# A change to a kernel

A Trainium2 kernel in Tile for eight cores. Each change is traced through the code before it is run; then its result is given, and at the end why.

## The inputs

From the reference program:

~~~python
D_MODEL = 1024
BATCH = 1
SEQ = 1024
DEPTH = 2
N_HEADS = 16
N_KV_HEADS = 4
HEAD_DIM = 64
GROUP = N_HEADS // N_KV_HEADS
ATTN_WIDTH = N_HEADS * HEAD_DIM
KV_WIDTH = N_KV_HEADS * HEAD_DIM
WINDOW = 128
BLOCK = 128
ATTN_IN = 2 * ATTN_WIDTH + 2 * KV_WIDTH
POOL_WIDTH = D_MODEL
POOL_WINDOWS = (2, 4, 8, 16)
N_POOL_GROUPS = len(POOL_WINDOWS)
POOL_GC = POOL_WIDTH // N_POOL_GROUPS
POOL_IN = 2 * POOL_WIDTH
N_MIXERS = 2
N_A = (DEPTH + 1) // 2
N_B = DEPTH // 2
EPS = 1e-6
DEPTH_2 = 1
GRID_W = 64
N_META = 16
NA_HEADS = 8
NA_HEAD_DIM = 64
NA_WIDTH = NA_HEADS * NA_HEAD_DIM
NA_WIN_H = 8
NA_WIN_W = 16
HG_HEADS = 4
HG_DK = 128
HG_DV = 128
HG_KDIM = HG_HEADS * HG_DK
HG_VDIM = HG_HEADS * HG_DV
HG_CHUNK = 16
D_FF = 4 * D_MODEL
IN_SPLIT = (NA_WIDTH, NA_WIDTH, NA_WIDTH,
            HG_KDIM, HG_KDIM, HG_KDIM, HG_VDIM, HG_VDIM,
            D_MODEL, D_MODEL)
IN_COLS = sum(IN_SPLIT)
_drawn_inputs = setup_float32
def setup_float32(seed=0):
    out = dict(first_inputs(seed))
    for name, value in second_inputs(seed + 1).items():
        if name != "x":
            out[name + "_2"] = value
    return out
def setup_float32(seed=0):
    import zlib
    import numpy as np
    out = dict(_drawn_inputs(seed))
    spreads = {}
    factors = {'attn_sinks': 8.0, 'hg_norm_2': 3.246, 'na_rpb_2': 8.0, 'hg_lb_logits_2': 3.477}
    for name, (base, spread) in spreads.items():
        noise = np.random.default_rng([zlib.crc32(name.encode()), seed]).standard_normal(out[name].shape)
        drawn = base * np.exp(spread * noise) if base else spread * noise
        out[name] = __import__('jax').numpy.asarray(drawn.astype(out[name].dtype))
    for name, factor in factors.items():
        out[name] = (out[name] * factor).astype(out[name].dtype)
    return out
def setup_inputs():
    return {k: jnp.asarray(v).astype(jnp.bfloat16) for k, v in setup_float32(0).items()}
~~~

## The kernel

This version passes the check below. Parts that the changes do not touch are left out, as marked.

~~~python
import ml_dtypes
import numpy as np
import concourse.bass as bass
import concourse.tile as tile
from concourse import mybir
from concourse.kernels.custom_comms.mesh import (
    tile_mesh_allgather_device,
    tile_mesh_alltoall_device,
)
BF = mybir.dt.bfloat16
F32 = mybir.dt.float32
U16 = mybir.dt.uint16
# ... lines 13 to 21 left out
LEVELS = (1, 2, 4, 8, 16, 32, 64)
def input_shard_spec():
    return {}
def _consts():
# ... lines 26 to 40 left out
        for gi, w in enumerate((2, 4, 8, 16)):
# ... lines 42 to 52 left out
    for hh in range(2):
        for cv in range(3):
            g, w0 = ((0, 0), (1, 8), (3, 32))[cv]
            for rl in range(8):
                for cl in range(16):
                    r, cc = 8 * hh + rl, 16 * g + cl
                    rs, cs = min(max(r - 4, 0), 8), min(max(cc - 8, 0), 48)
# ... lines 60 to 69 left out
        same = (i // (2 * h)) == (j // (2 * h))
# ... lines 71 to 75 left out
def kernel(tc, ins, outs):
    nc = tc.nc
    v, s, pe, gp, sy = nc.vector, nc.scalar, nc.tensor, nc.gpsimd, nc.sync
    C = {k: nc.inline_tensor(a, name="cst_" + k) for k, a in _consts().items()}
    pid = nc.partition_id()
    lo, hi = slice(0, 64), slice(64, 128)
    import contextlib
    with contextlib.ExitStack() as ctx:
        P = lambda name, bufs: ctx.enter_context(tc.sbuf_pool(name=name, bufs=bufs))
# ... lines 85 to 87 left out
        sp = P("small", 3)
# ... lines 89 to 93 left out
        def mm_bank():
            return psum.tile([128, 512], F32, name="mm", tag="mm")
        def tr_bank():
            return psumt.tile([128, 1024], BF, name="tr", tag="tr")
        def t2(name, shape=(128, 8, 128), dt=BF):
            return ap.tile(list(shape), dt, name=name, tag="t2", bufs=T2)
        def t4(name, shape=(128, 1024), dt=F32):
            return ap.tile(list(shape), dt, name=name, tag="t4", bufs=T4)
        def wtile():
            return wp.tile([128, 8, 512], BF, name="w", tag="w")
        def kpn(src, p=128):
            return src.rearrange("(k p) n -> p k n", p=p)
        def wload(src, c0, n=512):
# ... lines 107 to 111 left out
        sy.dma_start(out=x_own[:], in_=X[bass.ds(pid * 128, 128), :])
        sy.dma_start(out=x_prev[:], in_=X[bass.ds(((pid + 7) % 8) * 128, 128), :])
        ident = cp.tile([128, 128], BF, name="ident")
# ... lines 115 to 126 left out
        gp.memset(mhalf[:], -0.5)
        CT = dpool.tile([3, 16, 23, 32], BF, name="CT")
        def row_load(i, vec):
            n = 4 if i == 5 else 8
            sy.dma_start(out=rows[8 * i : 8 * i + n], in_=vec.rearrange("(k p) -> k p", p=128))
        W1 = ins["attn_w_in"][0]
        W2 = ins["pool_w_in"][0]
        WI = ins["w_in_2"][0]
        w_kv = wload(W1, 1024)
        sink = cp.tile([128, 16], BF, name="sink")
        sy.dma_start(out=sink[:], in_=ins["attn_sinks"][0:1, :].partition_broadcast(128).rearrange("p o n -> p (o n)"))
        w_q = [wload(W1, 0), wload(W1, 512)]
        row_load(2, ins["pool_scale"][0])
        row_load(3, ins["norm_mix_2"][0])
        w_z = [wload(W1, 1536), wload(W1, 2048)]
        row_load(4, ins["norm_mlp_2"][0])
        row_load(5, ins["hg_norm_2"][0])
        w_o1 = [wload(ins["attn_w_out"][0], 0), wload(ins["attn_w_out"][0], 512)]
        bands = cp.tile([128, 4, 128], BF, name="bands")
        sy.dma_start(out=bands[:], in_=C["bands"][bass.ds(pid, 1)].rearrange("o p g n -> (o p) g n"))
# ... lines 147 to 152 stand in the diff
        fg = cp.tile([128, 1024], BF, name="fg")
        sy.dma_start(out=fg[:], in_=ins["final_g"][:].partition_broadcast(128))
        w_o2 = [wload(ins["pool_w_out"][0], 0), wload(ins["pool_w_out"][0], 512)]
        nab = cp.tile([128, 6, 384], BF, name="nab")
        def bias_rows(hh):
            for rl in range(8):
                d0 = 4 + rl - 4 * hh
                gp.dma_start(
                    out=nab[rl * 16 : rl * 16 + 16, hh * 3 : hh * 3 + 3, :].rearrange("p c (a b) -> p c a b", a=12),
# ... lines 162 to 165 left out
        def put_gcol(r0, r1, names):
            tb = tr_bank()
            pe.transpose(tb[:, 0:r1], rows[0:r1], ident[0:r1, 0:r1])
            v.tensor_copy(gT[:, r0:r1], tb[:, r0:r1])
            for i, name in enumerate(names):
                gcol[name] = gT[:, r0 + 8 * i : r0 + 8 * i + (4 if name == "hg" else 8)]
        def sq(parts, n=128, eng="s"):
            ss = sp.tile([128, 2], F32, name="ss", tag="ss", bufs=4)
            for i, a in enumerate(parts):
                junk = sp.tile([128, 1024], BF, name="junk", tag="junk", bufs=1)
                w = a.shape[-1]
                if eng == "s":
                    s.activation(junk[:n, 0:w], a, ACT.Square, scale=1.0 / 32, accum_out=ss[:n, i : i + 1])
                else:
                    v.scalar_tensor_tensor(junk[:n, 0:w], a, 1.0 / 1024, a, ALU.mult, ALU.mult, accum_out=ss[:n, i : i + 1])
            return ss
        def rstd(ss, n=128, parts=2):
            if parts == 1:
                v.tensor_scalar(ss[:n, 0:1], ss[:n, 0:1], EPS, None, ALU.add)
            else:
                v.tensor_scalar(ss[:n, 0:1], ss[:n, 0:1], ss[:n, 1:2], EPS, ALU.add, ALU.add)
            if parts == 3:
                v.tensor_tensor(ss[:n, 0:1], ss[:n, 0:1], ss[:n, 2:3], ALU.add)
            r = sp.tile([128, 1], F32, name="r", tag="r", bufs=4)
            gp.tensor_tensor(r[:n], ss[:n, 0:1], mhalf[:n, 0:1], ALU.pow)
# ... lines 191 to 202 stand in the diff
            for i in range(2 if n < 128 else 1):
                v.tensor_tensor(
                    out3[:, 4 * i : 4 * i + 4], tbs[i][:, 0 : 4 * n].rearrange("p (k n) -> p k n", k=4),
                    gcol[gname][:, 4 * i : 4 * i + 4, None].to_broadcast([128, 4, n]), ALU.mult,
                )
            if n == 128:
                for k in range(4):
                    s.activation(out3[:, 4 + k], tbs[1][:, k * n : k * n + n], ACT.Copy, scale=gcol[gname][:, 4 + k : 5 + k])
        def silu2(dst, src, n=512):
            th = sp.tile([128, 512], F32, name="th", tag="th", bufs=2)
            s.activation(th[:, :n], src, ACT.Tanh, scale=0.5)
            v.scalar_tensor_tensor(dst, th[:, :n], 1.0, src, ALU.add, ALU.mult)
        hT = t4("hT", (128, 8, 256), BF)
        ss_own = sq([x_own[:]])
        for cv in range(3):
            zs = zt[:]
            s.dma_start(
                out=CT[cv].rearrange("c d b -> d c b"),
                in_=bass.AP(zs.tensor, zs.offset + 1 + 8 * cv, [list(zs.ap[0]), [1, 16], [1, 32]]),
            )
        r_own = rstd(ss_own, parts=1)
# ... lines 224 to 229 left out
        kTs = [ap.tile([128, 2, 256], BF, name=f"kT{i}", tag="t2", bufs=T2) for i in range(2)]
# ... lines 231 to 245 left out
        flat = lambda t: t.rearrange("p j n -> p (j n)")
# ... lines 247 to 258 left out
        def att_m(u):
            c, two = divmod(u, 2)
# ... lines 261 to 279 left out
        def att_e(u):
            banks, nm, es = st[u]
            pr = sp.tile([128, 4, 256], BF, name="pr", tag="pr", bufs=2)
# ... lines 283 to 287 left out
        def att_n(u):
            pr, den, es = st[u]
# ... lines 290 to 294 left out
        def att_t(u):
            pr = st[u][0]
            tb = tr_bank()
# ... lines 298 to 303 left out
        def att_o(u):
            c, two = divmod(u, 2)
# ... lines 306 to 346 left out
        PC = [(0, slice(0, 512)), (1, slice(512, 768)), (1, slice(768, 1024))]
        def cols_mm(xT, w, ks, banks, i):
            n, cs = PC[i]
# ... lines 350 to 353 left out
        def first_half(xT, w):
            banks = [mm_bank() for _ in PC]
# ... lines 356 to 361 left out
        def square(src, dst):
            junk = sp.tile([128, 1024], BF, name="junk", tag="junk", bufs=1)
            s.activation(junk[:, 0 : src.shape[-1]], src, ACT.Square, scale=1.0 / 32, accum_out=dst)
        att_t(3)
        x1_banks = [mm_bank() for _ in PC]
        cols_mm(yT, w_o1, range(4), x1_banks, 0)
        att_o(3)
        att_y(1)
        for i in (1, 2):
            cols_mm(yT, w_o1, range(4), x1_banks, i)
        x1 = t4("x1")
        ss_x1 = sp.tile([128, 4], F32, name="ss_x1", tag="ss1")
        for i, cs, b in second_half(yT, w_o1, x1_banks):
            v.tensor_tensor(x1[:, cs], b, x_own[:, cs], ALU.add)
# ... lines 376 to 387 stand in the diff
            halo_trig = cc.last_trigger
            cc.wait_inc(cc.sems[0], 16, acquire=[uh[:]])
        def after(d, trigger):
            tc.add_manual_dep(
# ... lines 392 to 405 stand in the diff
            (128, 2048, 64), (192, 2560, 64),
            (256, 1536, 64), (320, 1024, 64),
            (0, 0, 64), (64, 512, 64),
        ):
            d = sy.dma_start(out=wtp[:, :, dst : dst + n], in_=kpn(WI[:, bass.ds(pid * 64 + src, n)]))
            after(d, halo_trig)
        sy.dma_start(out=wtp[:, :, 384:512], in_=kpn(WI[:, bass.ds((pid // 2) * 128 + 3072, 128)]))
        for i in range(2):
            sy.dma_start(out=wtp[:, :, 512 + 128 * i : 640 + 128 * i], in_=kpn(WI[:, bass.ds(pid * 128 + 4096 + 1024 * i, 128)]))
        w_g = wload(WI, 3584)
        namt = wtile()
        namv = namt[:].rearrange("p a b -> p (a b)")[:, 0:2304].rearrange("p (c n) -> p c n", c=6)
        sy.dma_start(out=namv, in_=C["nam"][:])
        jrev = cp.tile([128, 128], BF, name="jrev")
        sy.dma_start(out=jrev[:], in_=C["jrev"][:])
        lvl = cp.tile([128, 11, 32], U16, name="lvl")
        sy.dma_start(out=lvl[:], in_=C["lvl"][:])
        nfg = cp.tile([128, 1024], BF, name="nfg")
        sy.dma_start(out=nfg[:], in_=ins["norm_final_2"][:].partition_broadcast(128))
        bias_rows(1)
        szs = t2("szs")
        pT = t2("pT")
        for c in range(2):
            spz = t2("spz", (128, 4, 128))
            zb = proj_T(w_pz[c], h1T)
            if c == 0:
                pb, hb = [mm_bank(), mm_bank()], mm_bank()
                pb4 = [t[:].rearrange("p (c n) -> p c n", c=4) for t in pb]
                hb8 = hb[:, 0:128].rearrange("p (c n) -> p c n", c=8)
                for ct in range(8):
                    pe.matmul(pb4[ct // 4][:, ct % 4, :], u[:, ct * 128 : ct * 128 + 128], bands[:, ct // 2, :], start=True, stop=True)
                s.copy(pT[:, 0:4, 16:], pb4[0][:, :, 16:])
                v.tensor_copy(pT[:, 4:8, 16:], pb4[1][:, :, 16:])
# ... lines 439 to 444 stand in the diff
        for ct in range(8):
            pe.matmul(hb8[:, ct], uh[:, ct * 128 : ct * 128 + 128], halo[:, ct // 2, :], start=True, stop=True)
        v.tensor_tensor(pT[:, :, 0:16], hb8, hh16[:], ALU.add)
        y2T = t2("y2T")
        for c in range(2):
            b = mm_bank()
            for j in range(4):
                g, m = (4 * c + j) // 2, (4 * c + j) % 2
                for k in range(2):
                    pe.matmul(b[:, j * 128 : j * 128 + 128], w_mix[:, 2 * g + k, m * 128 : m * 128 + 128], pT[:, 2 * g + k, :], start=k == 0, stop=k == 1)
            v.scalar_tensor_tensor(flat(y2T[:, 4 * c : 4 * c + 4, :]), b[:], 0.5, flat(szs[:, 4 * c : 4 * c + 4, :]), ALU.mult, ALU.mult)
        x2_banks = [mm_bank() for _ in PC]
        x2, y2 = t4("x2"), t4("y2")
        ss1 = sp.tile([128, 4], F32, name="ss1", tag="ss1")
        ss2 = sp.tile([128, 4], F32, name="ss2", tag="ss2")
        for i in range(3):
            _, cs, b = cols_mm(y2T, w_o2, range(8), x2_banks, i)
            v.tensor_tensor(x2[:, cs], b, x1[:, cs], ALU.add)
            v.tensor_tensor(y2[:, cs], x2[:, cs], fg[:, cs], ALU.mult)
            square(x2[:, cs], ss1[:, i : i + 1])
            square(y2[:, cs], ss2[:, i : i + 1])
        v.tensor_scalar(ss1[:, 0:1], ss1[:, 0:1], ss1[:, 1:2], EPS, ALU.add, ALU.add)
        v.tensor_tensor(ss2[:, 0:1], ss2[:, 0:1], ss2[:, 1:2], ALU.add)
        v.tensor_tensor(ss1[:, 0:1], ss1[:, 0:1], ss1[:, 2:3], ALU.add)
        v.tensor_scalar(ss2[:, 0:1], ss1[:, 0:1], EPS, ss2[:, 0:1], ALU.mult, ALU.add)
        v.tensor_tensor(ss2[:, 0:1], ss2[:, 0:1], ss2[:, 2:3], ALU.add)
        ra = sp.tile([128, 1], F32, name="ra", tag="ra")
        gp.tensor_tensor(ra[:], ss2[:, 0:1], mhalf[:, 0:1], ALU.pow)
        rx = sp.tile([128, 1], F32, name="rx", tag="rx")
        gp.tensor_tensor(rx[:], ss1[:, 0:1], mhalf[:, 0:1], ALU.pow)
        aT = t2("aT")
        to_T(y2[:], ra, "nx", aT[:])
        aTp = [t4(f"aT{i}", (128, 8, 2, 128), BF) for i in range(4)]
        with tc.collective(replica_groups=G, shared_outs=[a[:] for a in aTp], sems=4) as cc:
            for i in range(4):
                cc.remote_dma_broadcast_einops(aTp[i][:], aT[:, 2 * i : 2 * i + 2, :], remote_sem=cc.sems[i], repeat="R p k t -> S p R k t")
            trig = cc.last_trigger
            for i in range(4):
                cc.wait_inc(cc.sems[i], 16, acquire=[aTp[i][:]])
        x3 = t4("x3")
        v.tensor_scalar(x3[:], y2[:], rx[:], None, ALU.mult)
        sgT = t2("sgT", (128, 4, 128))
# ... lines 487 to 502 stand in the diff
        ivm = ap.tile([16, 128], BF, name="ivm")
        nvm = ap.tile([16, 64], BF, name="nvm")
        b = mm_bank()
        for t in range(2):
            for k in range(8):
                pe.matmul(b[:, t * 16 : t * 16 + 16], wtp[:, k, t * 128 : t * 128 + 128], amT[:, k, :], start=k == 0, stop=k == 7)
        v.tensor_copy(nak[:, 0:16], b[hi, 0:16])
        s.activation(u_[:, 0:16], b[:, 16:32], ACT.Tanh, scale=0.5)
        b = mm_bank()
        for k in range(8):
# ... lines 513 to 519 stand in the diff
            d = sy.dma_start(out=out[:, 0:h], in_=src[:, 0:h])
            sy.dma_start(out=out[:, h:], in_=src[:, h:])
            if not first:
                after(d, trig)
                first.append(d)
        def full(src, c0):
            t = wtile()
            wload2(t[:], kpn(src[:, c0 : c0 + 512]))
# ... lines 528 to 530 left out
        wload2(rows4(w_hg), kpn(ins["w_hg_out_2"][0]))
        w_na = []
        for n in range(2):
            t = wtile()
            wload2(t[0:64], kpn(ins["w_na_out_2"][0][:, 512 * n : 512 * n + 512], 64))
            w_na.append(t)
        w_ow = [full(ins["w_o_2"][0], 512 * n) for n in range(2)]
        w_up = [full(ins["w_up_2"][0], 512 * n) for n in range(8)]
        w_dn = []
        for n in range(8):
# ... lines 541 to 591 stand in the diff
                    pe.matmul(b[:, j * 128 : j * 128 + 128], aTp[k // 2][:, 4 * half + j, k % 2, :], wtp[:, k, 384:512], start=k == 0, stop=k == 7)
            s.copy(flat(iv[:, 4 * half : 4 * half + 4, :]), b[:])
# ... lines 594 to 600 stand in the diff
            nb = (NT - n0) // (2 * h)
            fl = lambda t: t[:, n0:].rearrange("p (b two h) -> p b two h", two=2, h=h)
# ... lines 603 to 631 stand in the diff
            w = max(h, 32)
            for c in range(8):
                o = slice(c * w, c * w + w)
                for blk in range(128 // (2 * h) if h >= 32 else 4):
                    if h >= 32:
                        r0, r1 = 2 * h * blk, 2 * h * blk + h
                        pe.matmul(bf[r0 : r0 + h, o], T3[lo, c, r0 : r0 + h], T3[lo, c, r1 : r1 + h], start=True, stop=True)
                        pe.matmul(bb[r1 : r1 + h, o], T3[hi, c, r1 : r1 + h], T3[hi, c, r0 : r0 + h], start=True, stop=True)
                    else:
                        r0 = 32 * blk
                        pe.matmul(bf[r0 : r0 + 32, o], T3[lo, c, r0 : r0 + 32], T3[lo, c, r0 : r0 + 32], start=True, stop=True)
                        pe.matmul(bb[r0 : r0 + 32, o], T3[hi, c, r0 : r0 + 32], T3[hi, c, r0 : r0 + 32], start=True, stop=True)
            lev[h] = (bf, bb, w)
        def level_out(h):
            bf, bb, w = lev[h]
            for t, bk in enumerate((bf, bb)):
                b3 = bk[:, 0 : 8 * w].rearrange("p (c n) -> p c n", c=8)
                if h >= 32:
                    for blk in range(64 // h):
                        r = (2 * h * blk, 2 * h * blk + h)
                        (s.copy if t == 0 else v.tensor_copy)(At[r[t] : r[t] + h, :, r[1 - t] : r[1 - t] + h], b3[r[t] : r[t] + h])
                elif h == 1 and t == 0:
                    v.tensor_copy(Ac[:], b3)
# ... lines 655 to 677 stand in the diff
            b = mm_bank()
            lq = naq[:, i * 128 : i * 128 + 128]
# ... lines 680 to 703 stand in the diff
            pt = na[i]
            if g == 0:
                na["ob"] = mm_bank()
            ob = na["ob"]
            o = slice(g * 128, g * 128 + 128)
            for j in range(3):
                pe.matmul(ob[lo, o], vw[:, hh + j, g, :], pt[:, j * 128 : j * 128 + 128], start=j == 0, stop=False, skip_group_check=True)
            pe.matmul(ob[lo, o], nvm[:], pt[0:16, 384:512], start=False, stop=True, skip_group_check=True)
            if g == 3:
                o4 = ob[lo].rearrange("p (g r c) -> p r g c", g=4, r=8)
                dst = ona4[:, 8 * hh : 8 * hh + 8, :].rearrange("p r (g c) -> p r g c", g=4)
                (s.copy, v.tensor_copy)[hh](dst, o4)
        tgl = t4("tgl", (128, 8, 2, 128), BF)
# ... lines 717 to 797 stand in the diff
                o = slice(j * 128, j * 128 + 128)
                for k in range(8):
                    pe.matmul(bnas[n][:, o], w_na[n][0:64, k, o], onr[:, k, :], start=k == 0, stop=k == 7)
        tas = t4("tas", (128, 8, 128))
        for n in range(2):
            v.scalar_tensor_tensor(tas[:, 4 * n : 4 * n + 4], tg[:, 4 * n : 4 * n + 4, 0, :], 1.0, bnas[n][:].rearrange("p (j t) -> p j t", j=4), ALU.add, ALU.mult)
        o4 = t2("o4", (128, 4, 128), F32)
        ohr4 = ohr[:].rearrange("p (h two) n -> p h two n", two=2)
        v.tensor_tensor(o4[:], ohr4[:, :, 0], ohr4[:, :, 1], ALU.add)
        ssq = sp.tile([128, 4], F32, name="ssq", tag="ssq")
        for i in range(4):
            junk = sp.tile([128, 1024], BF, name="junk", tag="junk", bufs=1)
            s.activation(junk[:, 0:128], o4[:, i], ACT.Square, scale=128**-0.5, accum_out=ssq[:, i : i + 1])
        rq = sp.tile([128, 4], F32, name="rq", tag="rq")
        v.tensor_scalar(ssq[:], ssq[:], EPS, None, ALU.add)
        gp.tensor_tensor(rq[:], ssq[:], mhalf[:], ALU.pow)
        og = t2("og", (128, 512))
        for i in range(4):
            v.tensor_scalar(og[:, i * 128 : i * 128 + 128], o4[:, i], rq[:, i : i + 1], None, ALU.mult)
        tb = tr_bank()
# ... lines 818 to 869 left out
~~~

## The check

Each version is built for the chip and then run in the instruction-level simulator with its race detector on. The run must end, and the outputs must be finite and agree with the reference within bounds. A version can fail by a data race, a semaphore race, a deadlock, NaN or inf, wrong values, a read of memory that it has not written, or a refusal by the build. The simulator fills memory that was never written with NaN and refuses most reads of bytes that still belong to an earlier tile. Tile gives a tile its slot at its first write; tiles of one tag take their slots in the order in which the code first writes them, while other ready work may be reordered; a deadlock over slots is found when the kernel is built. The race detector takes semaphore waits and drains, with what follows from them, as order. Queue order serves between TensorE's matmuls and transposes, except in the row-tile case below; on another engine it does not order a compute instruction's write after an earlier compute instruction's read, whatever the distance. It also counts as data races, when nothing orders them, two engines on one PSUM bank and 32-partition quadrant, reads included; two matmuls from different row tiles of one tiling mode into one bank and quadrant; and two Pool instructions in which different Q7 cores both read or both write the same 16 partitions, the cores being counted from each operand's start partition. A wait on an engine's compute instruction covers its earlier compute instructions. Most reads of SBUF or PSUM bytes last written under another tensor's name are refused, padding included.

## Change 1, to the kernel above

~~~diff
--- before.py
+++ after.py
@@ -147,6 +147,14 @@
         halo = cp.tile([128, 4, 16], BF, name="halo")
         sy.dma_start(out=halo[:], in_=C["halo"][bass.ds(pid, 1)].rearrange("o p g n -> (o p) g n"))
         w_u = [wload(W2, 0), wload(W2, 512)]
+        meta = t2("meta", (16, 1024))
+        sy.dma_start(out=meta[:], in_=ins["meta_tokens_2"][:])
+        lbl = ap.tile([128, 2], BF, name="lbl")
+        for d in range(2):
+            sy.dma_start(
+                out=lbl[64 * d : 64 * d + 64, :],
+                in_=ins["hg_lb_logits_2"][d, :, bass.ds(pid * 64, 64)].rearrange("j c -> c j"),
+            )
         w_pz = [wload(W2, 1024), wload(W2, 1536)]
         w_mix = wtile()
         sy.dma_start(out=w_mix[:, :, 0:256], in_=ins["pool_w_mix"][0].rearrange("g (k p) n -> p (g k) n", p=128))
@@ -191,12 +199,17 @@
             return r
         halves = [slice(0, 512), slice(512, 1024)]
         def to_T(src, r, gname, out3, n=128, split=True):
+            h = scaled(src, r, n, split)
+            transposed(h, gname, out3, n)
+        def scaled(src, r, n=128, split=True):
             h = sp.tile([128, 1024], BF, name="h", tag="h", bufs=2)
             v.tensor_scalar(h[:n, halves[0]], src[:, halves[0]], r[:n], None, ALU.mult)
             if split:
                 s.activation(h[:n, halves[1]], src[:, halves[1]], ACT.Copy, scale=r[:n])
             else:
                 v.tensor_scalar(h[:n, halves[1]], src[:, halves[1]], r[:n], None, ALU.mult)
+            return h
+        def transposed(h, gname, out3, n=128):
             tbs = [tr_bank(), tr_bank()]
             for k in range(8):
                 pe.transpose(tbs[k // 4][:, (k % 4) * n : (k % 4) * n + n], h[:n, k * 128 : (k + 1) * 128], ident[:n, :n])
@@ -376,12 +389,23 @@
             square(x1[:, cs], ss_x1[:, i : i + 1])
         h1T = t2("h1T")
         to_T(x1[:], rstd(ss_x1, parts=3), "n1", h1T[:])
+        h_meta = scaled(meta[:], rstd(sq([meta[:]], n=16), n=16, parts=1), 16, split=False)
+        lb = ap.tile([128, 4], F32, name="lb")
+        v.tensor_tensor(lb[:, 3:4], lbl[:, 1:2], lbl[:, 0:1], ALU.subtract)
+        v.tensor_scalar(lb[:, 3:4], lb[:, 3:4], 80.0, None, ALU.min)
+        s.activation(lb[:, 3:4], lb[:, 3:4], ACT.Exp)
+        v.tensor_scalar(lb[:, 1:2], lb[:, 3:4], 1.0, None, ALU.add)
+        v.reciprocal(lb[:, 0:1], lb[:, 1:2])
+        v.tensor_scalar(lb[:, 1:2], lb[:, 0:1], lb[:, 3:4], 0.5, ALU.mult, ALU.mult)
+        v.tensor_tensor(lb[:, 2:3], lb[:, 0:1], lb[:, 1:2], ALU.add)
+        v.tensor_scalar(lb[:, 3:4], lb[:, 1:2], -1.0, None, ALU.mult)
         u = t2("u", (128, 1024))
         for n in range(2):
             b = mm_bank()
             for k in range(8):
                 pe.matmul(b[:], h1T[:, k, :], w_u[n][:, k, :], start=k == 0, stop=k == 7)
             (s.copy, v.tensor_copy)[n](u[:, halves[n]], b[:])
+        amT = ap.tile([128, 8, 16], BF, name="amT")
         uh = t2("uh", (128, 1024))
         with tc.collective(replica_groups=G, shared_outs=[uh[:]], sems=1) as cc:
             cc.remote_dma_broadcast_einops(uh[:], u[112:128, :], remote_sem=cc.sems[0], repeat="R p f -> S (R p) f")
@@ -392,14 +416,6 @@
                 d.ins, trigger.ins.name,
                 mybir.DependencyInfo(mybir.DependencyClass.Sync, mybir.DependencyReason.DATA),
                 reason="the gather goes first",
-            )
-        meta = t2("meta", (16, 1024))
-        sy.dma_start(out=meta[:], in_=ins["meta_tokens_2"][:])
-        lbl = ap.tile([128, 2], BF, name="lbl")
-        for d in range(2):
-            sy.dma_start(
-                out=lbl[64 * d : 64 * d + 64, :],
-                in_=ins["hg_lb_logits_2"][d, :, bass.ds(pid * 64, 64)].rearrange("j c -> c j"),
             )
         wtp = ap.tile([128, 8, 768], BF, name="wtp", tag="t12", bufs=1)
         for dst, src, n in (
@@ -439,6 +455,7 @@
                 hh16 = sp.tile([128, 8, 16], F32, name="hh16", tag="hh16", bufs=1)
                 v.tensor_copy(hh16[:, 0:4], pb4[0][:, :, 0:16])
                 v.tensor_copy(hh16[:, 4:8], pb4[1][:, :, 0:16])
+                transposed(h_meta, "nx", amT[:], 16)
             silu2(flat(spz[:]), zb[:])
             gp_ps = gcol["ps"][:, 4 * c : 4 * c + 4, None].to_broadcast([128, 4, 128])
             v.tensor_tensor(szs[:, 4 * c : 4 * c + 4], spz[:], gp_ps, ALU.mult)
@@ -487,16 +504,6 @@
         silu2(flat(sgT[:]), proj_T(w_g, aT)[:])
         sgh = t2("sgh", (128, 4, 128))
         v.scalar_tensor_tensor(sgh[:], sgT[:], 0.5, gcol["hg"][:, :, None].to_broadcast([128, 4, 128]), ALU.mult, ALU.mult)
-        amT = ap.tile([128, 8, 16], BF, name="amT")
-        to_T(meta[:], rstd(sq([meta[:]], n=16), n=16, parts=1), "nx", amT[:], n=16, split=False)
-        lb = ap.tile([128, 4], F32, name="lb")
-        v.tensor_tensor(lb[:, 3:4], lbl[:, 1:2], lbl[:, 0:1], ALU.subtract)
-        v.tensor_scalar(lb[:, 3:4], lb[:, 3:4], 80.0, None, ALU.min)
-        s.activation(lb[:, 3:4], lb[:, 3:4], ACT.Exp)
-        v.tensor_scalar(lb[:, 1:2], lb[:, 3:4], 1.0, None, ALU.add)
-        v.reciprocal(lb[:, 0:1], lb[:, 1:2])
-        v.tensor_tensor(lb[:, 1:2], lb[:, 0:1], lb[:, 3:4], ALU.mult)
-        v.tensor_scalar(lb[:, 2:3], lb[:, 1:2], 0.5, None, ALU.mult)
         NT = 1040
         u_ = t4("u_", (128, NT))
         nak = t2("nak", (64, NT))
@@ -513,7 +520,7 @@
             pe.matmul(b[0:16, 0:192], amT[:, k, :], wtp[:, k, 320:512], start=k == 0, stop=k == 7)
         v.tensor_copy(nvm[:], b[0:16, 0:64])
         v.tensor_copy(ivm[:], b[0:16, 64:192])
-        gp.tensor_tensor(nab[:], nab[:], namv, ALU.add)
+        v.tensor_tensor(nab[:], nab[:], namv, ALU.add)
         first = []
         def wload2(out, src):
             h = out.shape[1] // 2
@@ -541,51 +548,75 @@
             t = wtile()
             wload2(rows4(t), kpn(ins["w_down_2"][0][512 * n : 512 * n + 512, :]))
             w_dn.append(t)
-        naq, qq, nvT, iv = t2("naq", (64, 1024)), t2("qq", (128, 1024)), t2("nvT", (128, 1024)), t2("iv")
+        naq, qq, iv = t2("naq", (64, 1024)), t2("qq", (128, 1024)), t2("iv")
         def tp(m0, half):
             b = mm_bank()
             for k in range(8):
                 pe.matmul(b[:], wtp[:, k, m0 : m0 + 128], aTp[k // 2][:, 4 * half : 4 * half + 4, k % 2, :], start=k == 0, stop=k == 7)
             return b
-        bz, bq0 = [mm_bank(), mm_bank()], mm_bank()
+        F, Sx, Px = t4("F", (128, NT)), t4("Sx", (128, NT)), t4("Px", (128, NT))
+        kk = t2("kk", (128, 1024))
+        W0 = (0, 8, 24, 32)
+        nvw = t4("nvw", (128, 4, 4, 4, 32), BF)
+        lb_, c_, lbc, nc_ = (lb[:, i : i + 1] for i in range(4))
+        gp.memset(Sx[hi, 0:16], 0.0)
+        gp.memset(Px[lo, 0:16], 0.0)
+        bz, bq = [mm_bank(), mm_bank()], [mm_bank()]
         for kp in range(4):
-            for b, m0, half in ((bz[0], 128, 0), (bz[1], 128, 1), (bq0, 256, 0)):
+            for b, m0, half in ((bz[0], 128, 0), (bz[1], 128, 1), (bq[0], 256, 0)):
                 for k in (2 * kp, 2 * kp + 1):
                     pe.matmul(b[:], wtp[:, k, m0 : m0 + 128], aTp[kp][:, 4 * half : 4 * half + 4, k % 2, :], start=k == 0, stop=k == 7)
         for half in range(2):
             s.activation(u_[:, 16 + 512 * half : 528 + 512 * half], bz[half][:], ACT.Tanh, scale=0.5)
+        bq.append(tp(256, 1))
+        ths = []
+        for half in range(2):
+            th = sp.tile([128, 512], F32, name="th", tag="th", bufs=2)
+            s.activation(th[lo], bq[half][lo, :], ACT.Tanh, scale=0.5)
+            ths.append(th)
+            if half == 0:
+                s.activation(Px[hi], u_[hi], ACT.Identity, scale=lb[hi, 3:4], bias=lb[hi, 1:2])
+        tots = {1: F}
+        def tot_of(h):
+            n0 = 0 if h <= 8 else 16
+            tot = tots[h]
+            tv = tot[:, n0 // h :].rearrange("p (b two) -> p b two", two=2) if h > 1 else tot[:].rearrange("p (b two) -> p b two", two=2)
+            return tv
+        def next_tot(h):
+            tv = tot_of(h)
+            nb = tv.shape[1]
+            nt = ap.tile([128, nb], F32, name=f"tot{h}")
+            v.tensor_tensor(nt[:, :, None], tv[:, :, 0:1], tv[:, :, 1:2], ALU.mult)
+            tots[2 * h] = nt
+        v.tensor_scalar(F[:], u_[:], lb[:, 1:2], lb[:, 2:3], ALU.mult, ALU.add)
+        v.tensor_scalar(Sx[lo], u_[lo], lb[lo, 3:4], lb[lo, 1:2], ALU.mult, ALU.add)
         for half in range(2):
             cs = halves[half]
-            b = tp(256, half) if half else bq0
-            th = sp.tile([128, 512], F32, name="th", tag="th", bufs=2)
-            s.activation(th[lo], b[lo, :], ACT.Tanh, scale=0.5)
-            v.scalar_tensor_tensor(qq[lo, cs], th[lo], 1.0, b[lo, :], ALU.add, ALU.mult)
-            gp.tensor_copy(qq[hi, cs], qq[lo, cs])
-            s.copy(nvT[hi, cs], b[hi, :])
-        v.tensor_scalar(u_[:], u_[:], 1.0, lb[:, 2:3], ALU.add, ALU.mult)
-        F = t4("F", (128, NT))
-        v.tensor_scalar(F[:], u_[:], lb[:, 0:1], None, ALU.add)
-        Sx, Px = t4("Sx", (128, NT)), t4("Px", (128, NT))
-        gp.memset(Sx[hi, 0:16], 0.0)
-        gp.memset(Px[lo, 0:16], 0.0)
-        v.tensor_scalar(Sx[lo], u_[lo], -1.0, lb[lo, 1:2], ALU.mult, ALU.add)
-        v.tensor_scalar(Px[hi], u_[hi], -1.0, lb[hi, 1:2], ALU.mult, ALU.add)
-        gp.tensor_tensor(Px[lo, 16:], qq[lo], F[lo, 16:], ALU.mult)
+            v.scalar_tensor_tensor(qq[lo, cs], ths[half][lo], 1.0, bq[half][lo, :], ALU.add, ALU.mult)
+            if half:
+                v.scalar_tensor_tensor(qq[hi, cs], ths[half][lo], 1.0, bq[half][lo, :], ALU.add, ALU.mult)
+            else:
+                gp.tensor_copy(qq[hi, cs], qq[lo, cs])
+                next_tot(1)
+            gp.tensor_tensor(Px[lo, 16 + 512 * half : 528 + 512 * half], qq[lo, cs], F[lo, 16 + 512 * half : 528 + 512 * half], ALU.mult)
         v.tensor_tensor(Sx[hi, 16:], qq[hi], F[hi, 16:], ALU.mult)
-        kk = t2("kk", (128, 1024))
-        v.tensor_copy(kk[lo], Sx[lo, 16:])
-        v.tensor_copy(kk[hi], Px[hi, 16:])
+        s.copy(kk[lo], Sx[lo, 16:])
+        s.copy(kk[hi], Px[hi, 16:])
         q3 = qq[:].rearrange("p (c t) -> p c t", c=8)
         k3 = kk[:].rearrange("p (c t) -> p c t", c=8)
-        for half in range(2):
+        def nv_windows(half):
+            b3 = bq[half][hi, :].rearrange("p (a r c) -> p a r c", r=4, c=64)
+            for g in range(4):
+                s.copy(nvw[hi, 2 * half : 2 * half + 2, g], b3[:, :, :, W0[g] : W0[g] + 32])
+        def qk(half):
             cs = halves[half]
             b = tp(0, half)
             s.activation(
                 naq[:, cs].rearrange("p (g r c) -> p r g c", g=4, r=8),
                 b[lo, :].rearrange("p (r g c) -> p r g c", g=4, r=8), ACT.Copy, scale=0.125,
             )
-            v.tensor_copy(nak[:, 16 + 512 * half : 528 + 512 * half], b[hi, :])
-        for half in range(2):
+            s.copy(nak[:, 16 + 512 * half : 528 + 512 * half], b[hi, :])
+        def ivs(half):
             b = mm_bank()
             for j in range(4):
                 for k in range(8):
@@ -594,7 +625,6 @@
         At, KsT, Qin = t2("At"), t2("KsT"), t2("Qin")
         Ac = ap.tile([128, 8, 32], BF, name="Ac", tag="t1", bufs=1)
         kmT = ap.tile([64, 16], BF, name="kmT")
-        tots = {1: F}
         lev = {}
         def level(h):
             n0 = 0 if h <= 8 else 16
@@ -603,29 +633,31 @@
             T = t2(f"T{h}", (128, NT))
             v.tensor_copy(fl(T)[:, :, 0], fl(Sx)[:, :, 0])
             s.copy(fl(T)[:, :, 1], fl(Px)[:, :, 1])
-            tot = tots[h]
-            tv = tot[:, n0 // h :].rearrange("p (b two) -> p b two", two=2) if h > 1 else tot[:].rearrange("p (b two) -> p b two", two=2)
+            tv = tot_of(h)
             e1, e0 = (tv[:, :, t : t + 1].to_broadcast([128, nb, h]) for t in (1, 0))
             if h < 64:
+                gp.tensor_tensor(fl(Px)[:, :, 1], fl(Px)[:, :, 1], e0, ALU.mult)
                 v.tensor_tensor(fl(Sx)[:, :, 0], fl(Sx)[:, :, 0], e1, ALU.mult)
-                gp.tensor_tensor(fl(Px)[:, :, 1], fl(Px)[:, :, 1], e0, ALU.mult)
             else:
                 f3 = lambda t: t.rearrange("p c (two h) -> p c two h", two=2)
                 Ko, Qo = f3(KsT[:]), f3(Qin[:])
+                gp.tensor_tensor(Qo[lo, :, 1], fl(Px)[lo, :, 1], e0[lo], ALU.mult)
+                s.copy(Ko[lo, :, 1], fl(Sx)[lo, :, 1])
+                s.copy(Ko[hi, :, 0], fl(Px)[hi, :, 0])
                 v.tensor_tensor(Ko[lo, :, 0], fl(Sx)[lo, :, 0], e1[lo], ALU.mult)
                 v.tensor_tensor(Ko[hi, :, 1], fl(Px)[hi, :, 1], e0[hi], ALU.mult)
-                s.copy(Ko[lo, :, 1], fl(Sx)[lo, :, 1])
-                s.copy(Ko[hi, :, 0], fl(Px)[hi, :, 0])
-                v.tensor_tensor(Qo[hi, :, 0], fl(Sx)[hi, :, 0], e1[hi], ALU.mult)
-                gp.tensor_tensor(Qo[lo, :, 1], fl(Px)[lo, :, 1], e0[lo], ALU.mult)
-                s.copy(Qo[hi, :, 1], fl(Sx)[hi, :, 1])
-                s.copy(Qo[lo, :, 0], fl(Px)[lo, :, 0])
-            nt = ap.tile([128, nb], F32, name=f"tot{h}")
-            v.tensor_tensor(nt[:, :, None], tv[:, :, 0:1], tv[:, :, 1:2], ALU.mult)
-            tots[2 * h] = nt
+            if h > 1:
+                next_tot(h)
             if h == 8:
                 v.tensor_copy(kmT[:], Sx[lo, 0:16])
             lev[h] = T
+        def q_in():
+            fl = lambda t: t[:, 16:].rearrange("p (b two h) -> p b two h", two=2, h=64)
+            e1 = tot_of(64)[:, :, 1:2].to_broadcast([128, 8, 64])
+            Qo = Qin[:].rearrange("p c (two h) -> p c two h", two=2)
+            v.tensor_tensor(Qo[hi, :, 0], fl(Sx)[hi, :, 0], e1[hi], ALU.mult)
+            s.copy(Qo[hi, :, 1], fl(Sx)[hi, :, 1])
+            s.copy(Qo[lo, :, 0], fl(Px)[lo, :, 0])
         def level_mm(h):
             T3 = lev[h][:, 16:].rearrange("p (c t) -> p c t", c=8)
             bf, bb = mm_bank(), mm_bank()
@@ -655,23 +687,31 @@
                 else:
                     n = 2 * (16, 8, 4, 2, 1).index(h) + t
                     v.copy_predicated(Ac[:], lvl[:, n : n + 1, :].to_broadcast([128, 8, 32]), b3)
-        W0 = (0, 8, 24, 32)
+        def diag_mm():
+            b = mm_bank()
+            for c in range(8):
+                for blk in range(4):
+                    r0 = 32 * blk
+                    pe.matmul(b[r0 : r0 + 32, c * 32 : c * 32 + 32], k3[:, c, r0 : r0 + 32], q3[:, c, r0 : r0 + 32], start=True, stop=True)
+            lev["d"] = b
+        def diag_out():
+            v.copy_predicated(Ac[:], lvl[:, 10:11, :].to_broadcast([128, 8, 32]), lev["d"][:, 0:256].rearrange("p (c n) -> p c n", c=8))
+        def merge():
+            for blk in range(4):
+                r = slice(32 * blk, 32 * blk + 32)
+                (v.tensor_copy, s.copy)[blk % 2](At[r, :, 32 * blk : 32 * blk + 32], Ac[r])
         vw = t2("vw", (128, 4, 4, 64))
-        nvw = t4("nvw", (128, 4, 4, 4, 32), BF)
         ona = t2("ona", (64, 8, 128))
-        nv3 = nvT[:].rearrange("p (r c) -> p r c", c=64)
         k3n = nak[:, 16:].rearrange("p (r c) -> p r c", c=64)
         ona4 = ona[:].rearrange("p s (r c) -> p (s r) c", c=64)
         na = {}
         def na_v():
-            for g in range(4):
-                gp.tensor_copy(nvw[hi, :, g], nv3[hi, :, W0[g] : W0[g] + 32].rearrange("p (a r) c -> p a r c", r=4))
             tb = tr_bank()
             for rb in range(4):
                 for g in range(4):
                     o = (rb * 4 + g) * 64
                     pe.transpose(tb[:, o : o + 64], nvw[hi, rb, g].rearrange("p r c -> p (r c)"), ident[hi, 64:128])
-            v.tensor_copy(vw[:].rearrange("p a b c -> p (a b c)"), tb[:])
+            s.copy(vw[:].rearrange("p a b c -> p (a b c)"), tb[:])
         def na_s(i):
             hh, g = divmod(i, 4)
             cv = (0, 1, 1, 2)[g]
@@ -680,24 +720,32 @@
             pe.matmul(b[:, 0:384], jrev[:], nab[:, hh * 3 + 2 - cv, :], start=True, stop=False, skip_group_check=True)
             pe.matmul(b[:, 0:384], lq, k3n[:, 4 * hh : 4 * hh + 12, W0[g] : W0[g] + 32], start=False, stop=True, skip_group_check=True)
             pe.matmul(b[:, 384:400], lq, nak[:, 0:16], start=True, stop=True, skip_group_check=True)
+            na[i] = b
+        def na_e(i):
+            b = na[i]
             nm = sp.tile([128, 1], F32, name="nm1", tag="nm1")
             v.tensor_reduce(nm[:], b[:, 0:400], AX.X, ALU.max, negate=True)
             pr = sp.tile([128, 400], BF, name="prn", tag="prn", bufs=3)
             den = sp.tile([128, 1], F32, name="den1", tag="den1")
             s.activation(pr[:], b[:, 0:400], ACT.Exp, bias=nm[:], accum_out=den[:])
             na[i] = pr, den
-        def na_t(i):
+        def na_n(i):
             pr, den = na[i]
             rd = sp.tile([128, 1], F32, name="rd1", tag="rd1")
             v.reciprocal(rd[:], den[:])
             v.tensor_scalar(pr[:], pr[:], rd[:], None, ALU.mult)
+        def na_t(i):
+            pr = na[i][0]
             tb = tr_bank()
             for j in range(3):
                 pe.transpose(tb[:, j * 128 : j * 128 + 128], pr[:, j * 128 : j * 128 + 128], ident[:])
             pe.transpose(tb[0:16, 384:512], pr[:, 384:400], ident[:])
+            na[i] = tb
+        def na_c(i):
+            tb = na[i]
             pt = sp.tile([128, 512], BF, name="ptn", tag="ptn", bufs=3)
-            v.tensor_copy(pt[:, 0:384], tb[:, 0:384])
-            v.tensor_copy(pt[0:16, 384:512], tb[0:16, 384:512])
+            s.copy(pt[:, 0:384], tb[:, 0:384])
+            s.copy(pt[0:16, 384:512], tb[0:16, 384:512])
             na[i] = pt
         def na_o(i):
             hh, g = divmod(i, 4)
@@ -717,81 +765,126 @@
         def gate(gi, half):
             b = tp(512 + 128 * gi, half)
             s.activation(tgl[:, 4 * half : 4 * half + 4, gi, :], b[:].rearrange("p (r t) -> p r t", r=4), ACT.Tanh, scale=0.5)
-        gates = [(gi, half) for gi in range(2) for half in range(2)]
-        for i in range(10):
-            if i < 7:
-                level(LEVELS[i])
-            if i < 8:
-                na_s(i)
-            if 1 <= i < 9:
-                na_t(i - 1)
-            if i < 7:
-                level_mm(LEVELS[i])
-            if i == 1:
-                na_v()
-            if i < 4:
-                gate(*gates[i])
-            if 2 <= i < 10:
-                na_o(i - 2)
-            if i < 7:
-                level_out(LEVELS[i])
-            if i == 7:
-                b = mm_bank()
-                for c in range(8):
-                    for blk in range(4):
-                        r0 = 32 * blk
-                        pe.matmul(b[r0 : r0 + 32, c * 32 : c * 32 + 32], k3[:, c, r0 : r0 + 32], q3[:, c, r0 : r0 + 32], start=True, stop=True)
-                v.copy_predicated(Ac[:], lvl[:, 10:11, :].to_broadcast([128, 8, 32]), b[:, 0:256].rearrange("p (c n) -> p c n", c=8))
-                for blk in range(4):
-                    r = slice(32 * blk, 32 * blk + 32)
-                    (v.tensor_copy, s.copy)[blk % 2](At[r, :, 32 * blk : 32 * blk + 32], Ac[r])
-            if i == 6:
-                tot = tots[128]
-                Dc = ap.tile([128, 8], F32, name="Dc")
-                gp.tensor_copy(Dc[lo], tot[lo])
-                for j in range(8):
-                    gp.tensor_copy(Dc[hi, j : j + 1], tot[hi, 7 - j : 8 - j])
-                tb = tr_bank()
-                pe.transpose(tb[0:16, 0:64], kmT[:], ident[lo, 0:64])
-                km = ap.tile([16, 64], BF, name="km")
-                v.tensor_copy(km[:], tb[0:16, 0:64])
-                St = t4("St", (128, 8, 128))
-                b = mm_bank()
-                pe.matmul(b[lo, 0:128], km[:], ivm[:], start=True, stop=True)
-                v.tensor_copy(St[lo, 0, :], b[lo, 0:128])
-                gp.memset(St[hi, 0, :], 0.0)
-                tb = tr_bank()
-                Kst = t2("Kst")
-                for c in range(8):
-                    pe.transpose(tb[:, c * 128 : c * 128 + 128], KsT[:, c, :], ident[:])
-                s.copy(flat(Kst[:, 0:4]), tb[:, 0:512])
-                v.tensor_copy(flat(Kst[:, 4:8]), tb[:, 512:1024])
-                U = [mm_bank(), mm_bank()]
-                for j in range(7):
-                    for half, c in ((lo, j), (hi, 7 - j)):
-                        pe.matmul(U[j // 4][half, (j % 4) * 128 : (j % 4) * 128 + 128], Kst[:, c, half], iv[:, c, :], start=True, stop=True)
-                for j in range(7):
-                    v.scalar_tensor_tensor(St[:, j + 1, :], St[:, j, :], Dc[:, j : j + 1], U[j // 4][:, (j % 4) * 128 : (j % 4) * 128 + 128], ALU.mult, ALU.add)
-                Sb = t2("Sb")
-                s.copy(Sb[lo], St[lo])
-                for c in range(8):
-                    gp.tensor_copy(Sb[hi, c], St[hi, 7 - c])
-        oh = t2("oh")
-        for half in range(2):
+        Kst, Sb, oh = t2("Kst"), t2("Sb"), t2("oh")
+        Dc = ap.tile([128, 8], F32, name="Dc")
+        km = ap.tile([16, 64], BF, name="km")
+        St = t4("St", (128, 8, 128))
+        def state_init():
+            tot = tots[128]
+            gp.tensor_copy(Dc[lo], tot[lo])
+            for j in range(8):
+                gp.tensor_copy(Dc[hi, j : j + 1], tot[hi, 7 - j : 8 - j])
+            gp.memset(St[hi, 0, :], 0.0)
+            tb = tr_bank()
+            pe.transpose(tb[0:16, 0:64], kmT[:], ident[lo, 0:64])
+            s.copy(km[:], tb[0:16, 0:64])
             b = mm_bank()
-            for j in range(4):
-                c = 4 * half + j
-                o = j * 128
-                pe.matmul(b[:, o : o + 128], At[:, c, :], iv[:, c, :], start=True, stop=False)
-                pe.matmul(b[:, o : o + 128], Qin[:, c, :], Sb[:, c, :], start=False, stop=True)
-            s.activation(flat(oh[:, 4 * half : 4 * half + 4, :]), b[:], ACT.Copy, scale=0.5)
+            pe.matmul(b[lo, 0:128], km[:], ivm[:], start=True, stop=True)
+            s.copy(St[lo, 0, :], b[lo, 0:128])
+        def state_t():
+            tbs = [tr_bank(), tr_bank()]
+            for i, c in enumerate((0, 7, 1, 6, 2, 5, 3, 4)):
+                pe.transpose(tbs[i // 4][:, (i % 4) * 128 : (i % 4) * 128 + 128], KsT[:, c, :], ident[:])
+            v.tensor_copy(flat(Kst[:, 0:4]), tbs[0][:, 0:512])
+            s.copy(flat(Kst[:, 4:8]), tbs[1][:, 0:512])
+        def state_u():
+            U = [mm_bank(), mm_bank()]
+            slot = {0: 0, 7: 1, 1: 2, 6: 3, 2: 4, 5: 5, 3: 6, 4: 7}
+            for j in range(7):
+                for half, c in ((lo, j), (hi, 7 - j)):
+                    pe.matmul(U[j // 4][half, (j % 4) * 128 : (j % 4) * 128 + 128], Kst[:, slot[c], half], iv[:, c, :], start=True, stop=True)
+            lev["U"] = U
+        def scan(j):
+            v.scalar_tensor_tensor(St[:, j + 1, :], St[:, j, :], Dc[:, j : j + 1], lev["U"][j // 4][:, (j % 4) * 128 : (j % 4) * 128 + 128], ALU.mult, ALU.add)
+        def state_out():
+            bA, bB = mm_bank(), mm_bank()
+            for i, c in enumerate((3, 4, 2, 5, 1, 6, 0, 7)):
+                b = (bA, bB)[i // 4]
+                o = slice((c - 2) * 128, (c - 1) * 128) if i < 4 else slice((c % 4) * 128 if c < 2 else (c - 4) * 128, ((c % 4) + 1) * 128 if c < 2 else (c - 3) * 128)
+                pe.matmul(b[:, o], At[:, c, :], iv[:, c, :], start=True, stop=False)
+                pe.matmul(b[:, o], Qin[lo, c, :], Sb[lo, c, :], start=False, stop=False)
+                pe.matmul(b[:, o], Qin[hi, c, :], Sb[hi, 7 - c, :], start=False, stop=True)
+            s.activation(flat(oh[:, 2:6, :]), bA[:], ACT.Copy, scale=0.5)
+            v.tensor_scalar(flat(oh[:, 0:2, :]), bB[:, 0:256], 0.5, None, ALU.mult)
+            v.tensor_scalar(flat(oh[:, 6:8, :]), bB[:, 256:512], 0.5, None, ALU.mult)
         tg = t4("tg", (128, 8, 2, 128), BF)
         onr = t2("onr", (64, 8, 128))
         ohr = t2("ohr")
         a2a = lambda o, i_: tile_mesh_alltoall_device(tc, o, i_, "R P S F -> S P R F", replica_groups=G)
-        a2a(tg[:].rearrange("p s g t -> p s (g t)"), tgl[:].rearrange("p s g t -> p s (g t)"))
+        nv_windows(0)
+        level(1)
+        qk(0)
+        nv_windows(1)
+        level_mm(1)
+        level(2)
+        level_out(1)
+        qk(1)
+        level_mm(2)
+        level(4)
+        level_out(2)
+        na_s(0)
+        level_mm(4)
+        ivs(0)
+        na_v()
+        level(8)
+        level_out(4)
+        na_e(0)
+        level_mm(8)
+        na_s(1)
+        ivs(1)
+        level(16)
+        level_out(8)
+        na_n(0)
+        diag_mm()
+        level_mm(16)
+        na_t(0)
+        gate(0, 0)
+        level(32)
+        level_out(16)
+        na_e(1)
+        na_c(0)
+        diag_out()
+        level_mm(32)
+        level(64)
+        state_init()
+        na_o(0)
+        na_s(2)
+        state_t()
+        level_mm(64)
+        q_in()
+        na_n(1)
+        state_u()
+        level_out(32)
+        na_t(1)
+        gate(0, 1)
+        for j in range(3):
+            scan(j)
+        merge()
+        level_out(64)
+        v.tensor_copy(Sb[:, 0:4], St[:, 0:4])
+        for j in range(3, 7):
+            scan(j)
+        v.tensor_copy(Sb[:, 4:8], St[:, 4:8])
+        state_out()
+        a2a(ohr[:], oh[:])
+        na_e(2)
+        na_c(1)
+        na_s(3)
+        na_o(1)
+        for i in range(2, 8):
+            na_n(i)
+            na_t(i)
+            if i < 7:
+                na_e(i + 1)
+            if i < 6:
+                na_s(i + 2)
+            na_c(i)
+            if i < 4:
+                gate(1, i - 2)
+            na_o(i)
+            if i == 3:
+                a2a(tg[:].rearrange("p s g t -> p s (g t)"), tgl[:].rearrange("p s g t -> p s (g t)"))
         a2a(onr[:], ona[:])
-        a2a(ohr[:], oh[:])
         bnas = [mm_bank(), mm_bank()]
         for n in range(2):
             for j in range(4):
~~~

### Trace

1. The diff, hunk by hunk.
 - `meta` (tag t2) and `lbl` loads move ahead of `w_pz`.
 - `to_T` splits into `scaled` (tag h, bufs 2) and `transposed` (two tr banks).
 - The `h_meta` and `lb` arithmetic moves after `h1T`, with new meanings for lb columns 1 to 3; `transposed(h_meta, "nx", amT[:], 16)` moves into the pool loop.
 - The `nab` add goes from Pool to VectorE.
 - `nvT` goes and `nvw` is filled straight from `bq`; F, Sx, Px and `qq` are re-derived; `tot_of` and `next_tot` are split out.
 - `level` loses the hi part of Qin to `q_in`; `diag_mm`, `diag_out` and `merge` become functions.
 - `na_s` and `na_t` split into na_s/na_e and na_n/na_t/na_c.
 - The state part becomes `state_init`, `state_t`, `state_u`, `scan`, `state_out`; the loop is written flat, and the a2a order becomes ohr, tg, onr.

2. Is `gcol["nx"]` set when `transposed` reads it? No printed line calls `put_gcol`. The old code used "nx" at `to_T(y2[:], ra, "nx", aT[:])`. Between the new use and that one nothing is left out, so the call stands earlier.
 The h tags run x1, h_meta, y2. With two slots, y2's h takes x1's, whose transposes come earlier in the code. `amT` is written before `wtp` multiplies it.

3. Is the `lb` algebra the same? Let a = 1/(1+e).
 - Old: lb1 = a·e, lb2 = lb1/2, u' = (u+1)·lb2, F = u'+a, Sx = lb1−u'.
 - New: c = a·e/2 in column 1, a+c in column 2, −c in column 3.
 - F = u·c + a + c equals the old F. Sx = −c·u + c equals 2c − c·u − c. Px[hi] by `ACT.Identity` with scale −c and bias c is the same value.
 Columns 1 and 3 are overwritten only after their last use as 1+e and e. The values agree.

4. Totals. F has 1040 columns, so `next_tot(1)` gives 520, then 260, 130, 65. At h = 16, `tot[:, 1:]` has 64 columns and gives 32; h = 32 gives 16 and h = 64 gives 8, which `Dc` needs. `next_tot(1)` runs before `level(2)` reads `tots[2]`, and `next_tot(64)` runs in `level(64)` before `state_init`. All have a writer first.

5. `nvw` from PSUM. `bq[half][hi, :]` is 512 columns seen as a=2, r=4, c=64, and the destination `nvw[hi, 2*half : 2*half+2, g]` is 2×4×32. The shapes match, ScalarE may read PSUM, and `na_v` comes after both halves. The second `qq[hi]` write has inputs th[lo] in SBUF and bq[lo] in PSUM: one PSUM tensor input, within the Trainium skill's limit on VectorE.

6. Slots. T2, T4 and the mm count are not printed, so only a comparison is possible.
 - t4: aTp ×4, x3, u_, F, Sx, Px is nine both before and after. Later aTp ×4, x3, Sx, Px, tgl and St is again nine, since `nvw` ends at `na_v` and F at `level(1)`.
 - t2 near level 64: sgh, nak, naq, iv, vw, T32, T64, Qin, KsT, Kst, At, and no longer qq and kk. The old loop held qq and kk until i = 7, and ona besides, so it held more.
 - `meta` is held through the attention, whose tiles are left out.

7. Can mm banks deadlock? At `state_u` the older holders are bf32, bb32, ob, na_s(2) and bf64, bb64. The two U banks may have to wait for `level_out(32)`, written later. That reads only bf32/bb32 and writes At, with no need of U, so it can proceed. `gate(0, 1)` may wait on the VectorE half of `level_out(64)` or the scans, which do not need the gate either. No cycle shows.

8. State order. `state_t` puts chunks 0,7,1,6 in the first bank and 2,5,3,4 in the second; the `slot` map is 0:0, 7:1, 1:2, 6:3, 2:4, 5:5, 3:6, 4:7, which agrees. The old Sb[hi,c] = St[hi,7−c]; the new Sb copies St and reads `Sb[hi, 7 - c, :]`, the same data.
 Columns in `state_out`: c = 3, 4, 2, 5 go to (c−2)·128 of bA, chunks 2..5 in order. c = 1 and 0 go to 128 and 0 of bB; c = 6 and 7 go to 256 and 384. The evacuations match.

9. What does splitting the Qin product do on the array? Old: `pe.matmul(b[:, o : o + 128], Qin[:, c, :], Sb[:, c, :], start=False, stop=True)`, one matmul over 128 rows. New:
 `pe.matmul(b[:, o], Qin[lo, c, :], Sb[lo, c, :], start=False, stop=False)`
 `pe.matmul(b[:, o], Qin[hi, c, :], Sb[hi, 7 - c, :], start=False, stop=True)`
 The first has operands on partitions 0–63, the second on 64–127. The Trainium skill's TensorE page takes the row position from the operands' start partition, so these are two row tiles, 0 and 64, of one mode (64 rows, 128 columns). Both write `b[:, o]`: all four quadrants, the same bank, the same columns.

10. Does anything order that pair? First trip, c = 3: lo reads Sb[lo,3] from the first copy, hi reads Sb[hi,4] from the second. Its wait is on a VectorE copy, which does not wait for the lo matmul. Second trip, c = 4: lo reads Sb[lo,4] and hi reads Sb[hi,3]; both copies were already waited for, so no wait at all stands between them. A middle trip, c = 5, and the last, c = 7, are alike: hi reads Sb[hi,2] and Sb[hi,0].
 The full-height `At` matmul stands before lo, not between lo and hi. Tile gives two TensorE instructions queue order only, and that does not serve across row tiles of one mode that write one bank and quadrant. The Trainium skill's PSUM page says that two such writes into one bank × quadrant raise a collision or give silently wrong sums, and that software must synchronise them.

11. Is this already in the kernel's printed part? `level_mm` puts its lo products in `bf` and its hi products in `bb`, different banks. `state_u` contracts over all 128 rows. `na_s` and `na_o` mix a full-height matmul with one from row 0, not two row tiles of one mode. So `state_out` brings the pattern in new.

12. Remaining places. `merge` writes At's 32-wide diagonal blocks, disjoint from the blocks of `level_out(32)` and `level_out(64)`. `diag_out` follows all Ac writes and precedes `merge`. `gate(1, 1)` is issued before the tg exchange. The Pool copy of `qq[lo]` and the Pool product over `qq[lo]` read from the same start partition, so the same cores read the same rows. Nothing else stands out.

13. Weighing: the algebra, totals, layouts and slot orders close as far as they are printed. The lo/hi pair in `state_out` goes unordered into one bank and quadrant for all eight chunks, whatever the schedule. The forecast is a data race, a PSUM conflict between row tiles 0 and 64. The remaining doubt is the unprinted slot counts.

Verdict before the run: it fails with a data race (chance of passing: 6 in 100).

### Result

The version failed with a data race.

~~~text
concourse.bass_interp.WorkerRaceCondition: Worker process crashed during simulation: 1 (exit code 1), 2 (exit code 1), 3 (exit code 1), 4 (exit code 1), 5 (exit code 1), 6 (exit code 1), 7 (exit code 1), 8 (exit code 1)
Worker 1 raised bass_rust.PsumBankConflict: PSUM bank conflict (core 0): PE WRITE(mm_1945) and the earlier PE WRITE(mm_1945) both use PSUM bank 5, partitions 0-31, and nothing orders them: the earlier instruction is PE instruction #2194 and engine PE is only synchronized with PE instructions through #2190. PSUM collision: two Tensor Engine matmuls from different row tiles (stationary operands at SBUF partitions 0 and 64, tiling mode 64x128) write the same PSUM bank quadrant (partitions 0-127 and 0-127) without ordering. The PE array runs different row tiles of one tiling mode concurrently; on  [cut]
Prior Instruction I-1948 :  PE Matmult out=[dt.float32@mm_1945_set+128:[[512, 128], [1, 128]]] in=[dt.bfloat16@Sb_1212_set+384:[[1024, 64], [1, 128]], dt.bfloat16@Qin_1205_set+384:[[1024, 64], [1, 128]]] start_tensor_calc=False stop_tensor_calc=False tile_size=(64, 128) tile_position=(0, 0) ldweights=False  layer=timed_kernel
Current Instruction I-1949 :  PE Matmult wait:S[DVE_88]>=176 out=[dt.float32@mm_1945_set+128:[[512, 128], [1, 128]]] in=[dt.bfloat16@Sb_1212_set+66048:[[1024, 64], [1, 128]], dt.bfloat16@Qin_1205_set+65920:[[1024, 64], [1, 128]]] start_tensor_calc=False stop_tensor_calc=True tile_size=(64, 128) tile_position=(64, 0) ldweights=False  layer=timed_kernel
Prior Instruction Traceback:
File "kernel.py", line 868, in kernel
state_out()
File "kernel.py", line 805, in state_out
pe.matmul(b[:, o], Qin[lo, c, :], Sb[lo, c, :], start=False, stop=False)
~~~

## Trying a fix

Steps 9 and 10 found this: #2194 (I-1948) and I-1949 are the `Qin[lo]` and `Qin[hi]` matmuls of chunk 3 into bank 5, row tiles 0 and 64. The message is cut after "concurrently; on". One full-height product is needed, so `Sb[hi]` must again hold reversed chunks.

~~~diff
--- before.py
+++ after.py
@@ -803,6 +803,5 @@
                 o = slice((c - 2) * 128, (c - 1) * 128) if i < 4 else slice((c % 4) * 128 if c < 2 else (c - 4) * 128, ((c % 4) + 1) * 128 if c < 2 else (c - 3) * 128)
                 pe.matmul(b[:, o], At[:, c, :], iv[:, c, :], start=True, stop=False)
-                pe.matmul(b[:, o], Qin[lo, c, :], Sb[lo, c, :], start=False, stop=False)
-                pe.matmul(b[:, o], Qin[hi, c, :], Sb[hi, 7 - c, :], start=False, stop=True)
+                pe.matmul(b[:, o], Qin[:, c, :], Sb[:, c, :], start=False, stop=True)
             s.activation(flat(oh[:, 2:6, :]), bA[:], ACT.Copy, scale=0.5)
             v.tensor_scalar(flat(oh[:, 0:2, :]), bB[:, 0:256], 0.5, None, ALU.mult)
@@ -862,8 +861,12 @@
         merge()
         level_out(64)
-        v.tensor_copy(Sb[:, 0:4], St[:, 0:4])
+        v.tensor_copy(Sb[lo, 0:4], St[lo, 0:4])
+        for j in range(4):
+            s.copy(Sb[hi, 7 - j], St[hi, j])
         for j in range(3, 7):
             scan(j)
-        v.tensor_copy(Sb[:, 4:8], St[:, 4:8])
+        v.tensor_copy(Sb[lo, 4:8], St[lo, 4:8])
+        for j in range(4, 8):
+            s.copy(Sb[hi, 7 - j], St[hi, j])
         state_out()
         a2a(ohr[:], oh[:])
~~~

`At` and `Qin` now each enter as full-height matmuls, so no row-tile pair is left in `state_out`. `Sb[hi, 7 - j]` takes `St[hi, j]` for all eight j, the old layout, and every byte of `Sb` is written before use. No tile or bank is added; only ScalarE copies are. The main risk is a second fault, hidden because the run stopped here, in the later exchanges or neighbourhood attention. The printed code shows none, so a pass is likely. Chance of passing: 85 in 100.

The patched version passed the check.

The run confirms that the unordered pair was what stopped the check and that no second fault lay behind it there; the patched version was not run on a chip. The patch cures the fault: one product over all 128 rows replaces the two halves. It gives up the two straight copies of `Sb`, for two VectorE copies of `lo` and eight ScalarE copies of `hi`. The try's "One full-height product is needed" says too much: the `hi` products could also go to a bank of their own, as in `level_mm`, and be added afterwards.

## Why change 1 failed

Queue order does not serve between TensorE matmuls of different row tiles of one tiling mode that write one PSUM bank and quadrant; the message, the stated check and the Trainium skill's PSUM page give this rule. Before the change, the single product over all 128 rows, with the reversal done in `Sb`, left no second row tile. The hazard is the chip's too: the PSUM page reports error 1004 at four or more fp32 columns per matmul for such a pair, and these write 128.

The trace in hindsight. The forecast was right, and steps 9 and 10 decided it. Step 10's reading that the hi matmul's wait is "on a VectorE copy" agrees with the printed `S[DVE_88]`. Step 1 is inexact in one place: `q_in` takes not only the hi part of Qin from `level` but also `s.copy(Qo[lo, :, 0], fl(Px)[lo, :, 0])`. That does not touch the forecast. The first run reached `state_out`, so the build found no slot deadlock, which settles the doubts of steps 6 and 7 about building; those steps rested on left-out sizes. Step 2 inferred the unseen `put_gcol` call for "nx". The patched version passed with the algebra of step 3 and the `slot` map and output columns of step 8 unchanged, so its outputs agree with the reference within the bounds; it went back to the old reversed layout of `Sb[hi]`, so the reversed read that step 8 also accepts was not tested.

To carry over. When a full-height matmul is split into partition halves that write one PSUM bank and quadrant, in the same columns or not, check the operands' start partitions: halves at 0 and 64 are different row tiles of one tiling mode, and TensorE queue order does not order their writes there. A wait or an explicit drain between them cures that, and so do different banks or, as in the patch, one full-height product.
